# A change to a kernel

A Trainium2 kernel in Tile. Each change is traced through the code before it is run; then its result is given, and at the end why.

## The inputs

From the reference program:

~~~python
D_MODEL = 1024
BATCH = 1
SEQ = 512
DEPTH = 1
D_MIX = D_MODEL
DN_WIDTH = D_MIX // 2
DN_HEAD_K = 128
DN_HEAD_V = 128
DN_HEADS = DN_WIDTH // DN_HEAD_V
CONV_WIDTH = 4
CHUNK = 64
DF_WIDTH = D_MIX - DN_WIDTH
DF_HEAD_QK = 64
DF_HEAD_V = 2 * DF_HEAD_QK
DF_HEADS = DF_WIDTH // DF_HEAD_V
Q_BLOCK = 128
EPS = 1e-6
DN_QK = DN_HEADS * DN_HEAD_K
DN_V = DN_HEADS * DN_HEAD_V
DF_QK = DF_HEADS * 2 * DF_HEAD_QK
DF_V = DF_HEADS * DF_HEAD_V
COL_SIZES = (DN_QK, DN_QK, DN_V, DN_V, DN_HEADS, DN_HEADS, DF_QK, DF_QK, DF_V, DF_V)
IN_COLS = sum(COL_SIZES)
COL_OFFSETS = tuple(int(o) for o in np.cumsum(COL_SIZES)[:-1])
N_META = 16
D_FF = 2816
RET_HEADS = 4
RET_DK = 256
RET_DV = 512
RET_CHUNK = 128
ATT_HEADS = 8
ATT_DH = 128
IDX_HEADS = 8
IDX_DH = 64
TOPK_MAX = 256
DSA_QBLOCK = 32
ROPE_THETA = 10000.0
RET_QK = RET_HEADS * RET_DK
RET_V = RET_HEADS * RET_DV
ATT_W = ATT_HEADS * ATT_DH
IDX_Q = IDX_HEADS * IDX_DH
D_IN = sum(IN_SPLITS)
_drawn_inputs = setup_inputs
def setup_inputs(seed=0):
    out = dict(first_inputs(seed))
    for name, value in second_inputs(seed + 1).items():
        if name != "x":
            out[name + "_2"] = value
    return out
def setup_inputs(seed=0):
    import zlib
    import numpy as np
    out = dict(_drawn_inputs(seed))
    spreads = {}
    factors = {'q_gain': 2.765,
     'k_gain': 3.041,
     'lambda_q1': 8.0,
     'lambda_k1': 8.0,
     'lambda_k2': 21.64,
     'df_out_gain': 2.93,
     'ffn1_norm_2': 5.893,
     'mix_norm_2': 4.23,
     'ffn2_norm_2': 7.811,
     'final_norm_2': 8.269,
     'lambda_q2': 3.98}
    for name, (base, spread) in spreads.items():
        noise = np.random.default_rng([zlib.crc32(name.encode()), seed]).standard_normal(out[name].shape)
        drawn = base * np.exp(spread * noise) if base else spread * noise
        out[name] = __import__('jax').numpy.asarray(drawn.astype(out[name].dtype))
    for name, factor in factors.items():
        out[name] = (out[name] * factor).astype(out[name].dtype)
    return out
~~~

## The kernel

This version passes the check below. Parts that the changes do not touch are left out, as marked.

~~~python
import math
from contextlib import ExitStack
import numpy as np
import concourse.bass as bass
import concourse.tile as tile
from concourse import mybir
from concourse._compat import with_exitstack
F32 = mybir.dt.float32
F32R = mybir.dt.float32r
AF = mybir.ActivationFunctionType
OP = mybir.AluOpType
AX = mybir.AxisListType
AFTER = mybir.DependencyInfo(mybir.DependencyClass.Sync, mybir.DependencyReason.DATA)
D = 1024
KB = 8
S = 512
NM = 16
T = S + NM
XW = 576
PLAIN = 3
FB = 8
EPS = 1e-6
LAMBDA_INIT = 0.8 - 0.6 * math.exp(-0.3 * 0)
FF = 2816
NEG = -1e30
GONE = -3e38
RH, RDK, RDV = 4, 256, 512
AH, DH = 8, 128
IH, IDH = 8, 64
TOPK = 128
IDX_SCALE = (IDH ** -0.5) * (IH ** -0.5)
# ... lines 32 to 37 left out
IN_OFF = {}
# ... lines 39 to 70 left out
def tiled(w, cols):
    k, n = w.shape[0] // 128, len(cols)
    out = np.empty((n, 128, k, 128), w.dtype)
    w3 = w.reshape(k, 128, -1)
    for i, c in enumerate(cols):
        out[i] = w3[:, :, c:c + 128].transpose(1, 0, 2)
    return out
# ... lines 78 to 123 left out
class Sides:
    def __init__(self):
        self.g = []
    def add(self, gen):
        e = [gen, 0]
        self.g.append(e)
        return e
    def tick(self):
        for e in list(self.g):
            if e[1] > 1:
                e[1] -= 1
                continue
            n = next(e[0], None)
            if n is None:
                self.g.remove(e)
            else:
                e[1] = n
    def drain(self, e=None):
        while (e in self.g) if e is not None else self.g:
            self.tick()
class Net:
    def __init__(self, ctx, tc, a):
        self.ctx, self.tc, self.nc, self.a = ctx, tc, tc.nc, a
        self.sides = Sides()
    def jobs(self, jobs):
        self.joblist = jobs
        self.j_dma = self.j_conv = self.k_conv = self.j_use = self.n_conv = self.n_use = 0
        self.p_dma = self.p_done = self.f_dma = self.f_done = 0
        self.raws, self.convd, self.wsums = {}, {}, {}
        self.bg, self.rate, self.due = iter(()), 0, 0
        self.kept = 0
        self.fpool = self.kslot = None
    def _dma(self, j):
        job = self.joblist[j]
        if job[0] == "f":
            t = self.fpool.tile([128, 4, 128], F32, name="fraw", tag="f4", bufs=FB)
            self.nc.sync.dma_start(t, self.quarter(*job[1]))
            self.f_dma += 1
        else:
            src, i, k0, nk = job
            t = self.wpool.tile([128, nk, src.shape[3]], F32, name="wraw", tag="wraw", bufs=self.RAWB)
            self.nc.sync.dma_start(t, src[i, :, k0:k0 + nk, :])
            self.p_dma += 1
        self.raws[j] = t
    def quarter(self, n, f, x):
        if x in "gu":
            return self.a[f"{n}_{'gate' if x == 'g' else 'up'}"][f, :, 0:4, :]
        if x in "GU":
            return self.a[f"{n}_{'gate' if x == 'G' else 'up'}"][f, :, 4:8, :]
        i = f - PLAIN
        return self.wsums[n][i // 2][i % 2, int(x) - 1]
    def sum_weights(self, n):
        nc, a = self.nc, self.a
        nf = 22 - PLAIN
        out = self.wsums[n] = [self.dram.tile([min(2, nf - i), 4, 128, 4, 128], F32, name=f"ws{n}{i}")
                               for i in range(0, nf, 2)]
        rows = lambda x: x.rearrange("n p k c -> p n k c")
        yield
        def src(i, x):
            f = PLAIN + 2 * i
            o = 4 if x in "GU" else 0
            return a[n + ("_gate" if x in "gG" else "_up")][f:f + out[i].shape[0], :, o:o + 4, :]
        steps = (((0, "u"), (2, "g")), ((0, "U"), (2, "u")), ((1, 0),), ((1, "g"),), ((3, 1),), ((3, "G"),))
        for i0 in range(0, len(out), 2):
            for j, step in enumerate(steps):
                for i in range(i0, min(i0 + 2, len(out))):
                    for d, x in step:
                        y = out[i][:, x] if isinstance(x, int) else src(i, x)
                        kw = {"accum_op": OP.add} if j in (1, 3, 5) else {}
                        yield nc.gpsimd.dma_start(rows(out[i][:, d]), rows(y), **kw)
    def sums(self, n, rate, after):
        self.bg, self.rate, self.due = self.sum_weights(n), rate, -rate * after
        next(self.bg)
    def _split(self, j, x):
        n, ncol = x.shape[1:]
        if j < len(self.joblist) - self.kept:
            hi, lo = (self.wpool.tile([128, n, ncol], F32R, name=y, tag=y, bufs=self.CONVB) for y in ("whi", "wlo"))
        else:
            hi, lo = self.keep(n)
        self.split_ins = self.nc.scalar.copy(hi, x)
        self.nc.vector.tensor_sub(lo, x, hi.bitcast(F32))
        return hi, lo
    def keep(self, n):
        if self.kslot is None:
            self.kslot = self.fpool.tile([128, 32, 128], F32R, name="khi", tag="tlo", bufs=1), 0
        k, i = self.kslot
        self.kslot = k, i + 4
        return k[:, i:i + n, :], self.fpool.tile([128, 4, 128], F32R, name="klo", tag="f4", bufs=FB)[:, 0:n, :]
    def _conv(self):
# ... lines 213 to 223 left out
        if self.due >= 1:
            self.due -= 1
            ins = next(self.bg, None)
            if ins is not None:
                self.tc.add_manual_dep(ins.ins, self.split_ins.ins.name, AFTER, reason="spread over the stage")
# ... lines 229 to 236 left out
    def prefetch(self, most=None):
        n = len(self.joblist) if most is None else most
        while self.j_dma < n:
            if self.joblist[self.j_dma][0] == "f":
                if self.fpool is None or self.f_dma - self.f_done >= FB:
                    return
            elif self.p_dma - self.p_done >= self.RAWB:
                return
            self._dma(self.j_dma)
            self.j_dma += 1
    def chunks(self, j):
        return -(-self.joblist[j][3] // self.CK) if self.joblist[j][0] != "f" else 1
    def w(self):
        j = self.j_use
        self.prefetch()
        self.convert()
        self.j_use += 1
        self.n_use += self.chunks(j)
        return self.convd.pop(j)
    def convert(self, free=0):
        while self.j_conv < self.j_dma and self.n_conv < self.n_use + free + self.CONVB:
            self._conv()
    def mm3(self, ps, whi, wlo, xhi, xlo, start, stop, **kw):
        mm = self.nc.tensor.matmul
        mm(ps, whi, xhi, start=start, stop=False, **kw)
        mm(ps, whi, xlo, start=False, stop=False, **kw)
        mm(ps, wlo, xhi, start=False, stop=stop, **kw)
    def setup(self):
        nc, a, ctx, tc = self.nc, self.a, self.ctx, self.tc
        pool = self.pp = ctx.enter_context(tc.tile_pool(name="pers", bufs=1))
        self.dram = ctx.enter_context(tc.tile_pool(name="dram", bufs=1, space=bass.MemoryType.DRAM))
        self.wpool = ctx.enter_context(tc.tile_pool(name="wts", bufs=1))
        self.RAWB, self.CONVB, self.CK = 2, 5, 4
        self.hT = pool.tile([128, KB, T], F32, name="hT")
        pool.tile([128, 32], F32, name="pad0")
        self.xhi = pool.tile([128, KB, XW], F32R, name="xhi")
        self.xlo = pool.tile([128, KB, XW], F32R, name="xlo")
        self.x0 = XW - T
        self.rT = pool.tile([128, T], F32, name="rT")
        self.ssq = pool.tile([128, T], F32, name="ssq")
        pool.tile([128, 40], F32, name="pad1")
        self.cst = pool.tile([128, 258], F32, name="cst")
# ... lines 279 to 281 left out
        self.par = pool.tile([128, 92 + 8 + 256], F32, name="par")
        self.ones = pool.tile([128, 128], F32, name="ones")
        self.eps = pool.tile([128, 4], F32, name="eps")
# ... lines 285 to 293 left out
        nc.vector.memset(self.ones, 1.0)
        for i, v in enumerate((EPS, 64 * EPS, 128 * EPS, 1.0)):
            nc.vector.memset(self.eps[:, i:i + 1], v)
    def x(self, k, a, b):
        c = slice(self.x0 + a, self.x0 + b)
        return self.xhi[:, k, c], self.xlo[:, k, c]
    def prep(self, k, g, t0=0):
        self.split(k, g, t0)
        self.square(k, t0)
    def split(self, k, g, t0=0):
        nc = self.nc
        h, gc = self.hT[:, k, t0:T], self.gain[g][:, k:k + 1]
        hi, lo = self.x(k, t0, T)
        nc.scalar.activation(hi, h, AF.Copy, scale=gc)
        nc.vector.scalar_tensor_tensor(lo, h, gc, hi.bitcast(F32), op0=OP.mult, op1=OP.subtract)
    def square(self, k, t0=0):
        nc = self.nc
        h, ss = self.hT[:, k, t0:T], self.ssq[:, t0:T]
        if k == 0:
            nc.scalar.activation(ss, h, AF.Square)
        else:
            sq = self.wpool.tile([128, T], F32, name="sqp", tag="sqp", bufs=1)
            nc.scalar.activation(sq[:, t0:T], h, AF.Square)
            nc.vector.tensor_add(ss, ss, sq[:, t0:T])
    def inv_rms(self, banks, w, sq, d):
        nc = self.nc
        n = w * len(banks)
        c = 128 if n % 128 == 0 else 88
        rc = self.wpool.tile([128, 8], F32, name="rc", tag="rc", bufs=1)[0:c, 0:n // c]
        cols = banks[0][0:c, 0:n // c]
        for i in range(n // c):
            for j, s in enumerate(sq):
                nc.tensor.matmul(cols[:, i:i + 1], s[:, c * i:c * i + c], self.ones[:, 0:1],
                                 start=j == 0, stop=j == len(sq) - 1)
        nc.scalar.activation(rc, cols, AF.Sqrt, scale=1.0 / d, bias=self.eps[0:c, 0:1])
        nc.vector.reciprocal(rc, rc)
# ... lines 330 to 333 left out
    def rstd(self, banks, t0=0):
        w = (T - t0) // len(banks)
        self.inv_rms(banks, w, [self.ssq[:, t0:T]], D)
        for i, b in enumerate(banks):
            self.nc.scalar.copy(self.rT[:, t0 + w * i:t0 + w * i + w], b[:, 0:w])
    def block1(self):
        nc, a, tc = self.nc, self.a, self.tc
        V, A, P, G = nc.vector, nc.scalar, nc.tensor, nc.gpsimd
        es = ExitStack()
        with es:
            pool = es.enter_context(tc.tile_pool(name="b1", bufs=1))
            lam, gqk, gdn, gdf, neglam = (pool.tile([128, n], F32, name=f"lam{i}") for i, n in enumerate((2, 1, 1, 1, 1)))
            adt = self.par[:, 92:100]
            eps1, eps128, one = (self.eps[:, i:i + 1] for i in (0, 2, 3))
            dfmask = pool.tile([128, 512], F32, name="dfmask")
            cols = self.par
            rTb = self.rT[:, NM:T]
            def params():
                V.tensor_mul(gqk, cols[:, 90:91], cols[:, 91:92])
                V.tensor_scalar(gdn, cols[:, 88:89], 0.5, None, op0=OP.mult)
                V.tensor_scalar(gdf, cols[:, 89:90], 0.5 * (1.0 - LAMBDA_INIT), None, op0=OP.mult)
                lamv = self.par[:, 100:356].rearrange("p (a b) -> p a b", a=4)
                V.tensor_mul(lamv[:, 0::2, :], lamv[:, 0::2, :], lamv[:, 1::2, :])
                V.reduce_sum(lam, lamv[:, 0::2, :], axis=AX.X)
                A.activation(lam, lam, AF.Exp)
                V.scalar_tensor_tensor(neglam, lam[:, 1:2], -LAMBDA_INIT, lam[:, 0:1], op0=OP.add, op1=OP.subtract)
            pw = es.enter_context(tc.tile_pool(name="b1w", bufs=2))
            psm = es.enter_context(tc.tile_pool(name="b1ps", bufs=1, space=bass.MemoryType.PSUM))
            def pmain():
                return psm.tile([128, 512], F32, name="pm", tag="pm", bufs=2)
            def pdn():
                return psm.tile([128, 512], F32, name="pd", tag="pd", bufs=2)
            def pdf():
                return psm.tile([128, 512], F32, name="pf", tag="pf", bufs=2)
            def pft():
                return psm.tile([128, 512], F32, name="pt", tag="pt", bufs=1)
            def tdn():
                return pw.tile([128, 512], F32, name="td", tag="td", bufs=2)
            def te():
                return pw.tile([128, 512], F32, name="te", tag="te", bufs=2)
            def tdf():
                return pw.tile([128, 512], F32, name="tf", tag="tf", bufs=5)
            p4 = lambda t: t.rearrange("p (c x) -> p c x", c=4)
            slot = [pool.tile([128, 2048], F32, name=f"slot{i}", tag=f"slot{i}") for i in range(9)]
            AT, VB, KBE, QT, KDEC, MT, KT = (p4(t) for t in slot[:7])
            half = lambda i, j, w: slot[i][:, 1024 * j:1024 * j + 1024].rearrange("p (a b) -> p a b", b=w)
            RW = [p4(slot[7]), p4(slot[8])]
            FM, X = half(7, 0, 32)[0:64], half(7, 1, 32)[0:64]
# ... lines 382 to 384 left out
            ODN = VB
            mh, ml = [], []
            small = pool.tile([128, 320], F32, name="small")
            used = [0]
            def cols_(n):
                used[0] += n
                return small[:, used[0] - n:used[0]]
# ... lines 392 to 431 left out
            def conv(b, dst):
                xc = xcs.pop(b)
                cw = lambda j: cols[:, 40 + 12 * j + b:41 + 12 * j + b]
                cv = tdn()
                dst = cv if dst is None else dst
                V.tensor_scalar(cv, xc[:, 3:515], cw(3), None, op0=OP.mult)
                for j in (2, 1, 0):
                    V.scalar_tensor_tensor(cv, xc[:, j:j + 512], cw(j), cv, op0=OP.mult, op1=OP.add)
                A.activation(dst, cv, AF.Silu)
                return dst
            def dn_v():
                for h in range(4):
                    while ("dnv", h) not in ready or "kcol" not in ready:
                        yield 1
                    vT = conv(8 + h, None)
                    yield 3
                    p = pft()
                    for c in range(4):
                        P.transpose(p[:, 128 * c:128 * c + 128], vT[:, 128 * c:128 * c + 128], self.ident)
                    V.tensor_tensor(p4(VB[:, h, :]), p4(p), b3(beta[:, 4 * h:4 * h + 4]), op=OP.mult)
                    ready.add(("vb", h))
            def dn():
# ... lines 454 to 480 left out
                rT = pw.tile([64, 128], F32, name="rT", bufs=1)
                V.tensor_copy(rT, p[0:64, 0:128])
                rd = self.dram.tile([4, 4, 512], F32, name="rd")
                nc.sync.dma_start(rd.rearrange("a h (c t) -> (a h c) t", t=128), rT)
                def rload(h):
                    nc.sync.dma_start(RW[h % 2], bass.AP(tensor=rd.tensor, offset=rd.offset + 512 * h,
                                                         ap=[[0, 128], [2048, 4], [1, 512]]))
# ... lines 488 to 529 left out
                db = self.dram.tile([4, 16, 32, 32], F32, name="db")
# ... lines 531 to 535 left out
                tmp = pool.tile([64, 256], F32, name="tmpX")
# ... lines 537 to 544 left out
                dx = self.dram.tile([4, 16, 32, 32], F32, name="dx")
# ... lines 546 to 586 left out
                XT = MT4
# ... lines 588 to 612 left out
                U, WT = VB, KBE
                St = pool.tile([128, 4, 128], F32, name="St")
# ... lines 615 to 644 left out
                for l, ii in ((mh, (0, 2)), (ml, (5, 4))):
                    l += [pool.tile([128, 4, 512], F32R, name="mixed", tag=f"slot{i}") for i in ii]
# ... lines 647 to 653 left out
            def osum(po, o, r):
                j = pw.tile([128, 128], F32, name="sqj", tag="sqj", bufs=2)
                for h in range(4):
                    A.activation(j, po[:, h, :], AF.Square, accum_out=r[:, h:h + 1])
                A.copy(o, po)
            def rms(r):
                A.activation(r, r, AF.Sqrt, scale=1.0 / 128, bias=eps1)
                V.reciprocal(r, r)
            def gate_out(ps, on, r, gcol, z, hi, lo):
                V.tensor_tensor(on, on, r[:, :, None].to_broadcast([128, 4, 128]), op=OP.mult)
                yield 1
                p = p4(ps())
                for h in range(4):
                    P.transpose(p[:, h, :], on[:, h, :], self.ident)
                V.scalar_tensor_tensor(on, p, gcol, z, op0=OP.mult, op1=OP.mult)
                A.copy(hi, on)
                V.tensor_sub(lo, on, hi.bitcast(F32))
            dq, dk, dv = {}, {}, {}
            def df_prep():
                for h in range(4):
                    rdf = pw.tile([128, 16], F32, name="rdf", tag="rdf", bufs=2)
# ... lines 675 to 690 left out
                    rT = pw.tile([8, 128], F32, name="rTf", tag="rTf", bufs=1)
                    V.tensor_copy(rT, p[0:8, 0:128])
                    rd = self.dram.tile([2, 512], F32, name="rdfd", tag="rdfd", bufs=2)
                    nc.sync.dma_start(rd.rearrange("o (c t) -> (o c) t", t=128), rT)
                    krow = pw.tile([128, 512], F32, name="krow", tag="krow", bufs=1)
# ... lines 696 to 701 left out
                    for x, z in (("q", dq[h]), ("k", dk[h])):
                        hi, lo = (pw.tile([128, 512], F32R, name=f"df{x}{y}", tag=f"df{x}{y}", bufs=1) for y in "hl")
# ... lines 704 to 714 left out
                    dv[h] = pw.tile([128, 4, 128], F32, name="dfv", tag="dfv", bufs=2)
                    A.copy(dv[h], p4(p))
                    ready.add(("dfp", h))
            def pfn():
                return psm.tile([128, 512], F32, name="pn", tag="po", bufs=1)
            def df_units():
                prs, wTs, pos = {}, {}, {}
                units = [(h, i) for h in range(4) for i in range(4)]
                st = pw.tile([128, 16, 8], F32, name="stf", tag="stf", bufs=1)
# ... lines 724 to 738 left out
                def weights(h, i):
                    n = 128 * (i + 1)
                    s = st[:, 4 * h + i, :]
                    pr = prs[h, i]
                    V.reciprocal(s[:, 4:6], s[:, 4:6])
                    V.tensor_mul(s[:, 5:6], s[:, 5:6], neglam)
                    V.tensor_scalar(pr[1][:, 0:n], pr[1][:, 0:n], s[:, 5:6], None, op0=OP.mult)
                    V.scalar_tensor_tensor(pr[0][:, 0:n], pr[0][:, 0:n], s[:, 4:5], pr[1][:, 0:n],
                                           op0=OP.mult, op1=OP.add)
                def transposes(h, i):
                    n = 128 * (i + 1)
                    pr = prs.pop((h, i))
                    p = pft()
                    for j in range(i + 1):
                        P.transpose(p[:, 128 * j:128 * j + 128], pr[0][:, 128 * j:128 * j + 128], self.ident)
                    wT = wTs[h, i] = pw.tile([128, 512], F32, name="wT", tag="wT", bufs=2)
                    A.copy(wT[:, 0:n], p[:, 0:n])
                def values(h, i):
                    wT = wTs.pop((h, i))
                    if i == 0:
                        pos[h] = p4(pfn())
                    for j in range(i + 1):
                        P.matmul(pos[h][:, i, :], wT[:, 128 * j:128 * j + 128], dv[h][:, j, :],
                                 start=j == 0, stop=j == i)
                    if i == 3:
                        osum(pos.pop(h), p4(ODF[:, h, :]), fss[:, 4 * h:4 * h + 4])
# ... lines 765 to 789 left out
            sides.add(df_units())
            def proj(m=128, ps=pmain):
                hi, lo = self.w()
                p = ps()
                for k in range(KB):
                    self.mm3(p[0:m, :], hi[k], lo[k], *self.x(k, NM, T), k == 0, k == KB - 1)
                    if k % 2 and k < 7:
                        sides.tick()
                return p
# ... lines 799 to 809 left out
            for nme, b0 in (("dnk", 4), ("dnq", 0), ("dnv", 8)):
                for h in range(4):
                    p = proj(ps=pdf if b0 == 4 and h < 2 else pmain)
                    xc = pw.tile([128, 515], F32, name="xc", tag="xc", bufs=2)
                    V.memset(xc[:, 0:3], 0.0)
# ... lines 815 to 818 left out
            for h in range(4):
                for nme, dst in (("dfq", dq), ("dfk", dk), ("dfvT", dv)):
                    p = proj()
                    if dst is dv:
                        t = dst["T", h] = pw.tile([128, 515], F32, name="xc", tag="xc", bufs=2)[:, 0:512]
                    else:
                        t = dst[h] = pw.tile([128, 512], F32, name=nme, tag=nme, bufs=2)
# ... lines 826 to 828 left out
            for nme, zt in (("dnz", zdn), ("dfz", zdf)):
                for h in range(4):
# ... lines 831 to 833 left out
                    th = pw.tile([128, 515], F32, name="xc", tag="xc", bufs=2)[:, 0:512]
# ... lines 835 to 838 left out
            sides.drain()
            self.x0 = 0
            for m in range(KB):
                hi, lo = self.w()
                p = pmain()
                for k in range(KB):
                    self.mm3(p, hi[k], lo[k], mh[k // 4][:, k % 4, :], ml[k // 4][:, k % 4, :],
# ... lines 846 to 848 left out
    def open_psum(self):
        if not hasattr(self, "psum"):
            self.psum = self.ctx.enter_context(self.tc.tile_pool(name="ps", bufs=1, space=bass.MemoryType.PSUM))
    def pmain(self):
        return self.psum.tile([128, 2, 512], F32, name="pm", tag="pm", bufs=2)
    def psc(self):
        return self.psum.tile([128, 512], F32, name="sc", tag="sc", bufs=2)
    def pst(self):
        return self.psum.tile([128, 512], F32, name="st", tag="st", bufs=1)
    def pso(self):
        return self.psum.tile([128, 512], F32, name="so", tag="so", bufs=1)
    def ffn(self, t0, done, split=KB, half_done=None):
        nc, tc = self.nc, self.tc
        V, A, P, G = nc.vector, nc.scalar, nc.tensor, nc.gpsimd
# ... lines 863 to 867 left out
        with tc.tile_pool(name="ff", bufs=1) as pool:
            r = self.rT[:, t0:T]
            def psum():
                c = 512 - parts[0][1]
                return self.pmain().rearrange("p a b -> p (a b)")[:, c:c + n]
            def product(p, hi, lo, x, k0, k1, first, last):
                for k in range(k0, k1):
                    for c, w in parts:
                        self.mm3(p[:, c:c + w], hi[k - k0], lo[k - k0], *x(k, c, c + w),
                                 first and k == k0, last and k == k1 - 1)
                    if k % 4 == 3:
                        sides.tick()
            xs = lambda k, u, v: self.x(k, t0 + u, t0 + v)
            pool.tile([128, 40 if n > 512 else 88], F32, name="pad")
            ahi = pool.tile([128, 11, n], F32R, name="ahi")
            alo = pool.tile([128, 11, n], F32R, name="alo")
            as_ = lambda k, u, v: (ahi[:, k, u:v], alo[:, k, u:v])
            thi = pool.tile([128, 4, 4, h], F32R, name="thi", tag="thi", bufs=1)
            tlo = pool.tile([128, 4, 4, h], F32R, name="tlo", tag="tlo", bufs=1)
            rh = pool.tile([128, n], F32, name="rh")
            self.fpool = pool
            def sums():
                hT, gc = self.hT, self.gain[1 if t0 == 0 else 3]
                for k in range(4):
                    y1, y2 = (pool.tile([128, n], F32, name="y", tag="y", bufs=2) for _ in range(2))
                    for y, kk in ((y1, k), (y2, k + 4)):
                        A.activation(y, hT[:, kk, t0:T], AF.Copy, scale=gc[:, kk:kk + 1])
                    yield 1
                    q = pool.tile([128, 4, h], F32, name="q", tag="q", bufs=1)
                    b11, b12, b21, b22 = y1[:, 0:h], y1[:, h:n], y2[:, 0:h], y2[:, h:n]
                    V.tensor_sub(q[:, 0], b11, b12)
                    V.tensor_sub(q[:, 2], b22, b12)
                    yield 1
                    V.scalar_tensor_tensor(q[:, 1], q[:, 0], -1.0, b22, op0=OP.mult, op1=OP.subtract)
                    V.scalar_tensor_tensor(q[:, 3], q[:, 1], -1.0, b21, op0=OP.mult, op1=OP.subtract)
                    yield 1
                    for u in (0, 2):
                        A.copy(thi[:, u:u + 2, k, :], q[:, u:u + 2])
                        V.tensor_sub(tlo[:, u:u + 2, k, :], q[:, u:u + 2], thi[:, u:u + 2, k, :].bitcast(F32))
                        yield 1
            def gated(f, u):
                A.copy(ahi[:, f, 0:n], u)
                V.tensor_sub(alo[:, f, 0:n], u, ahi[:, f, 0:n].bitcast(F32))
            def temp(x):
                return pool.tile([128, n], F32, name=x, tag=x, bufs=2)
            b11 = lambda k: self.x(k, t0, t0 + h)
            b21 = lambda k: self.x(k + 4, t0, t0 + h)
            b22 = lambda k: self.x(k + 4, t0 + h, T)
            t = lambda i: lambda k: (thi[:, i, k, :], tlo[:, i, k, :])
            def part(p, x, first=False, last=False):
                whi, wlo = self.w()
                for k in range(4):
                    for i, (y, z) in enumerate(((whi, 0), (whi, 1), (wlo, 0))):
                        ins = P.matmul(p, y[k], x(k)[z], start=first and k == i == 0, stop=last and k == 3 and i == 2,
                                       skip_group_check=True)
                        if k == i == 0:
                            tc.keep_in_program_order(ins)
            def pairs(f0, f1):
                def begin():
                    px = self.pmain()[:, 0, 0:h]
                    part(px, b11, first=True)
                    c1 = pool.tile([128, h], F32, name="c1", tag="c1", bufs=2)
                    A.copy(c1, px)
                    return px, c1
                def end(f, px, u, g):
                    part(px, t(3), last=True)
                    V.scalar_tensor_tensor(u[:, 0:h], px, -1.0, g[:, 0:h], op0=OP.mult, op1=OP.mult)
                    gated(f % 11, u)
                left = None
                nxt = begin()
                for f in range(f0, f1):
                    px, c1 = nxt
                    py = (self.pst, self.pso)[f % 2]()[:, 0:h]
                    pz = self.psc()[:, 0:h]
                    c2, c5 = (pool.tile([128, h], F32, name=x, tag=x, bufs=2) for x in ("c2", "c5"))
                    g, u = temp("g"), temp("u")
                    part(py, t(0), first=True)
                    A.copy(c5, py)
                    if left:
                        end(*left)
                    part(px, t(1))
                    A.copy(c2, px)
                    part(pz, b21, first=True, last=True)
                    V.tensor_add(g[:, 0:h], pz, c1)
                    part(py, b22, last=True)
                    V.tensor_add(g[:, h:n], py, c2)
                    V.tensor_mul(g, g, r)
                    A.activation(g, g, AF.Silu)
                    part(px, t(2))
                    V.tensor_add(u[:, h:n], px, c5)
                    V.scalar_tensor_tensor(u[:, h:n], u[:, h:n], -1.0, g[:, h:n], op0=OP.mult, op1=OP.mult)
                    left = f, px, u, g
                    if f + 1 < f1:
                        nxt = begin()
                end(*left)
            made = None
            for half in range(2):
                for f in range(11 * half, 11 * half + 11):
# ... lines 966 to 973 left out
                    if f == 0:
                        self.rstd([self.psc() for _ in range(2 if n > 512 else 1)], t0)
                        V.tensor_scalar(rh, r, 0.5, None, op0=OP.mult)
                        made = sides.add(sums())
# ... lines 978 to 985 left out
                for m in range(split if half else KB):
# ... lines 987 to 990 left out
                    product(p, hi, lo, as_, 6, 11, False, True)
                    if half and m == 0:
                        self.x0 = XW - T
                    y = temp("u")
                    V.tensor_mul(y, p, rh)
# ... lines 996 to 998 left out
            if split < KB:
                ws = [[x + y for x, y in zip(self.w(), self.w())] for m in range(split, KB)]
                for c in (slice(0, n // 2), slice(n // 2, n)):
                    x = slice(t0 + c.start, t0 + c.stop)
                    for m in range(split, KB):
# ... lines 1004 to 1010 left out
                        done(m, x)
                    half_done(x, self.psc())
            self.fpool = None
    def mixer(self):
        nc, a, tc = self.nc, self.a, self.tc
        V, A, P, G = nc.vector, nc.scalar, nc.tensor, nc.gpsimd
        sides = self.sides
        es = ExitStack()
        pool = es.enter_context(tc.tile_pool(name="mx", bufs=1))
        self.open_psum()
        pmain, psc, pst, pso = self.pmain, self.psc, self.pst, self.pso
        ident, r = self.ident, self.rT
        p4 = lambda t: t.rearrange("p (c x) -> p c x", c=4)
        def pmain1():
            return pmain()[:, 0, :]
        def table(i, tag):
            t = pool.tile([128, 2, T], F32, name="rope", tag=tag)
            nc.sync.dma_start(t, a["rope"][:, 2 * i:2 * i + 2, :])
            return t
        def scaled(t):
            for i in range(2):
                V.tensor_mul(t[:, i, :], t[:, i, :], r)
            return t
        nb = [NM + 128 * (i + 1) for i in range(4)]
        ball = pool.tile([128, sum(nb)], F32, name="bias")
        bias = [ball[:, sum(nb[:i]):sum(nb[:i + 1])] for i in range(4)]
        yr = pool.tile([128, KB, S], F32, name="yr")
        diag = pool.tile([128, 128], F32, name="diag")
# ... lines 1039 to 1041 left out
        def temp():
            return pool.tile([128, T], F32, name="rot", tag="rot", bufs=2)
        def proj(t0, m=128):
# ... lines 1045 to 1059 left out
        def split(hi, lo, x):
            A.copy(hi, x)
            V.tensor_sub(lo, x, hi.bitcast(F32))
        def rotate(dst, p, tab, t, half):
            tmp = temp()[:, 0:T - t]
            n = p.shape[0]
            V.tensor_mul(dst, p, tab[0:n, 0, t:T])
            for b in range(0, n, 2 * half):
                for i, o in ((b, b + half), (b + half, b)):
                    V.tensor_mul(tmp[o:o + half], p[i:i + half], tab[i:i + half, 1, t:T])
            V.tensor_add(dst, dst, tmp[0:n])
        qt0 = NM + 128
        iwT, relb = yr[:, 4, 0:384], [yr[:, 5, :], yr[:, 6, :]]
        iwN = pool.tile([128, 3, 8], F32, name="iwN")
        def index_keys(p, ikh, ikl):
            ik = yr[:, 3, :]
            rotate(ik[0:64], p[0:64], itab, NM, 32)
            V.scalar_tensor_tensor(iwT[64:72], p[64:72, 128:S], IDX_SCALE, r[64:72, qt0:T], op0=OP.mult, op1=OP.mult)
            A.copy(ik[64:128], ik[0:64])
            split(ikh, ikl, p4(ik))
        def indexer(iqh, iql, ikh, ikl):
# ... lines 1081 to 1107 left out
            for i in range(1, 4):
                acc = bias[i][:, NM:]
                for _ in range(TOPK // 8):
                    m8 = pool.tile([128, 8], F32, name="m8", tag="m8", bufs=2)
# ... lines 1112 to 1116 left out
        KJ = [(128 * j, min(128, T - 128 * j), max(0, 128 * j - NM)) for j in range(5)]
        OFF = [0, 512, 912, 0, 144]
        Q3 = KJ[3][2]
        K3 = KJ[3][0]
        def head_ret(h, pr, st):
# ... lines 1122 to 1161 left out
            for b in range(4):
# ... lines 1163 to 1174 left out
                else:
                    sq = pr.tile([128, S], F32, name="sqy", tag="sqy", bufs=1)
# ... lines 1177 to 1192 left out
        def ret_qk(h, pr):
            st = sts[h] = {}
            st["dec"] = pr.tile([128, T], F32, name="dec", tag="dec")
            for x, n in (("q", S), ("k", 384)):
                for y in "hl":
                    st[x + y] = [pr.tile([128, n], F32R, name=f"r{x}{y}{i}", tag=f"r{x}{y}{i}") for i in range(2)]
                st[x + "3"] = pr.tile([128, 2, 144], F32, name=f"r{x}3", tag=f"r{x}3")
            for x, t in (("q", NM), ("k", 0)):
                raw = []
                for i in range(2):
                    p = proj(t)
                    z = pr.tile([128, T], F32, name="raw", tag="raw", bufs=4)[:, 0:T - t]
# ... lines 1205 to 1224 left out
        def ret_vg(h, pr):
            st = sts[h]
            st["vh"] = pr.tile([128, 3, RDV], F32R, name="vh", tag="vh")
            st["vl"] = pr.tile([128, 3, RDV], F32R, name="vl", tag="vl")
            st["v3"] = pr.tile([128, 2, RDV], F32, name="v3", tag="v3")
            st["ATh"] = pr.tile([128, 1184], F32R, name="ATh", tag="ATh")
            st["ATl"] = pr.tile([128, 1184], F32R, name="ATl", tag="ATl")
            st["AT3"] = pr.tile([128, 160], F32, name="AT3", tag="AT3")
            st["y"] = pr.tile([128, 4, S], F32, name="y", tag="y")
            st["ss"] = pr.tile([128, S], F32, name="ss", tag="ss")
            st["yhi"] = pr.tile([128, 4, S], F32R, name="yhi", tag="yhi")
            st["ylo"] = pr.tile([128, 4, S], F32R, name="ylo", tag="ylo")
            sides.add(head_ret(h, pr, st))
            for b in range(4):
                p = proj(0)
                x = st["vT", b] = pr.tile([128, T], F32, name="raw", tag="raw", bufs=4)
# ... lines 1241 to 1243 left out
            for b in range(4):
                p = proj(NM)
                g = st["g", b] = pr.tile([128, S], F32, name="g", tag="g", bufs=2)
# ... lines 1247 to 1255 left out
        def ret_out(h):
            st = sts.pop(h)
            for m in range(KB):
                hi, lo = self.w()
                p = pmain1()
                for k in range(4):
                    self.mm3(p, hi[k], lo[k], st["yhi"][:, k, :], st["ylo"][:, k, :], k == 0, k == 3)
                if h == 0:
                    A.copy(yr[:, m, :], p)
                else:
                    V.tensor_add(yr[:, m, :], yr[:, m, :], p)
                sides.tick()
        scale = DH ** -0.5
        def attention(pd, hd, yahi, yalo):
            prs = {}
            turn = [0]
            def pst():
                turn[0] ^= 1
                return (self.pst, self.pso)[turn[0]]()
            units = [(h, i) for h in range(AH) for i in range(4)]
            def values_in(h):
# ... lines 1277 to 1280 left out
                d["vh"], d["vl"] = (pd.tile([128, 4, 128], F32R, name=f"v{x}", tag=f"v{x}") for x in "hl")
# ... lines 1282 to 1284 left out
                vm = d["vm"] = pd.tile([80, 128], F32R, name="vm", tag="vm", bufs=2)
# ... lines 1286 to 1290 left out
                d["PTh"], d["PTl"] = (pd.tile([128, 4, S], F32R, name=f"PT{x}", tag=f"PT{x}") for x in "hl")
                d["PM"] = pd.tile([80, S], F32R, name="PM", tag="PM", bufs=2)
                G.memset(d["PM"].bitcast(F32), 0.0)
            def scores(h, i):
                d = hd[h]
                n = nb[i]
                pr = prs[h, i] = pd.tile([128, T], F32, name="pr", tag="pr", bufs=3)
                s = pd.tile([128, 4], F32, name="rs", tag="rs", bufs=4)
# ... lines 1299 to 1311 left out
            def transposes(h, i):
# ... lines 1313 to 1320 left out
                PM = d["PM"]
# ... lines 1322 to 1324 left out
            def values(h):
                d = hd.pop(h)
                o = psc()
                P.matmul(o, d["vm"], d["PM"], start=True, stop=False)
                for j in range(4):
                    x = slice(128 * j, S)
                    self.mm3(o[:, x], d["vh"][:, j, :], d["vl"][:, j, :], d["PTh"][:, j, x], d["PTl"][:, j, x],
                             False, j == 3)
                split(yahi[:, h, :], yalo[:, h, :], o)
# ... lines 1334 to 1348 left out
        def att_v(h):
            d = hd[h] = {}
            p = proj(0)
            d["vT"] = pool.tile([128, T], F32, name="av", tag="av")
            V.tensor_mul(d["vT"], p, r)
            sides.tick()
        def att_qk(h, pd):
            for x, t in (("q", NM), ("k", 0)):
                p = proj(t)
                z = pd.tile([128, T], F32, name="pr", tag="pr", bufs=3)[:, 0:T - t]
                rotate(z, p, atab, t, 64)
                hd[h][x + "h"], hd[h][x + "l"] = (
                    pd.tile([128, T - t], F32R, name=f"a{x}{y}", tag=f"a{x}{y}", bufs=2) for y in "hl")
                split(hd[h][x + "h"], hd[h][x + "l"], z)
                sides.tick()
            ready.add(("av", h))
        hd = {}
        self.rstd([psc(), psc()])
        rtab, itab = table(0, "rope0"), table(2, "rope1")
        with tc.tile_pool(name="ret", bufs=1) as pr:
            ret_qk(0, pr)
            ih, il = (pr.tile([128, 4, S], F32R, name=f"i{x}", tag="yhi" if x == "h" else "ylo") for x in "hl")
# ... lines 1371 to 1390 left out
        pool2 = es.enter_context(tc.tile_pool(name="mg", bufs=1))
        pool2.tile([128, 16], F32, name="padm")
        yahi = pool2.tile([128, AH, S], F32R, name="yahi")
        yalo = pool2.tile([128, AH, S], F32R, name="yalo")
        inner = ExitStack()
        pd = inner.enter_context(tc.tile_pool(name="dsa", bufs=1))
# ... lines 1397 to 1403 left out
        for m in range(KB):
            p = proj(NM)
            g = pd.tile([128, T], F32, name="pr", tag="pr", bufs=3)[:, 0:S]
# ... lines 1407 to 1412 left out
        pd = es.enter_context(tc.tile_pool(name="mg2", bufs=1))
        mhi = pd.tile([128, KB, S], F32R, name="mhi")
        mlo = pd.tile([128, KB, S], F32R, name="mlo")
        for m in range(KB):
            p = proj(NM)
            g = pd.tile([128, S], F32, name="g", tag="g", bufs=2)
# ... lines 1419 to 1436 left out
    def final(self, out):
        nc, tc = self.nc, self.tc
        V, A, P = nc.vector, nc.scalar, nc.tensor
        dummy = self.eps[:, 3:4]
        with tc.tile_pool(name="fin", bufs=1) as pool:
            hgs = []
            ss, late = self.ssq, pool.tile([128, T], F32, name="sq7")
            rc = pool.tile([128, S // 2], F32, name="rcol")
            self.kept = 4
            def done(m, x):
                if not hgs:
                    hgs.append(self.fpool.tile([128, KB, S], F32, name="hg", tag="thi", bufs=1))
                h = self.hT[:, m, x]
                g = hgs[0][:, m, x.start - NM:x.stop - NM]
                if m == 0:
                    A.activation(ss[:, x], h, AF.Square)
                    A.activation(dummy, ss[:, NM:NM + 1], AF.Sqrt)
                elif m < KB - 1:
                    sq = self.wpool.tile([128, T], F32, name="sqp", tag="sqp", bufs=1)
                    A.activation(sq[:, x], h, AF.Square)
                    V.tensor_add(ss[:, x], ss[:, x], sq[:, x])
                else:
                    A.activation(late[:, x], h, AF.Square)
                A.activation(g, h, AF.Copy, scale=self.gain[4][:, m:m + 1])
            def half_done(x, p):
                p = p[:, 0:S // 2]
                self.inv_rms([p], S // 2, [ss[:, x], late[:, x]], D)
                A.copy(rc, p)
                hg, y = hgs[0], slice(x.start - NM, x.stop - NM)
                for m in range(KB):
                    o = hg[:, m, y]
                    if m in (2, 5):
                        nc.gpsimd.tensor_mul(o, o, rc)
                    else:
                        V.tensor_mul(o, o, p)
                    if m % 2 == 0 or m == KB - 1:
                        k = max(m - 1, 0) if m % 2 == 0 else m
                        (nc.scalar if m % 4 == 2 else nc.sync).dma_start(
                            out[:, k:m + 1, y], hg[:, k:m + 1, y])
            self.ffn(NM, done, KB - 2, half_done)
def jobs(a):
# ... lines 1478 to 1511 left out
def kernel_body(ctx: ExitStack, tc: tile.TileContext, a, out):
    net = Net(ctx, tc, a)
    net.jobs(jobs(a))
    net.setup()
    net.sums("ffn1", 0.8, 42)
    net.block1()
    net.rate = 0.36
    net.ffn(0, lambda m, x: net.prep(m, 2))
    net.sums("ffn2", 0.36, 34)
    net.mixer()
    net.final(out)
def kernel(**inputs):
# ... lines 1524 to 1528 left out
    args = {n: nc.dram_tensor(f"in_{n}", v.shape, mybir.dt.from_np(v.dtype), kind="ExternalInput").ap()
            for n, v in arrays.items()}
    out = nc.dram_tensor("out_0_dram", (128, KB, S), F32, kind="ExternalOutput").ap()
# ... lines 1532 to 1537 left out
~~~

## The check

Each version is built for the chip and then run in the instruction-level simulator with its race detector on. The run must end, and the outputs must be finite and agree with the reference within bounds. A version can fail by a data race, a semaphore race, a deadlock, NaN or inf, wrong values, a read of memory that it has not written, or a refusal by the build. The simulator fills memory that was never written with NaN and refuses most reads of bytes that still belong to an earlier tile. Tile gives a tile its slot at its first write; tiles of one tag take their slots in the order in which the code first writes them, while other ready work may be reordered; a deadlock over slots is found when the kernel is built.

## Change 1, to the kernel above

~~~diff
--- before.py
+++ after.py
@@ -269,8 +269,8 @@
         self.RAWB, self.CONVB, self.CK = 2, 5, 4
         self.hT = pool.tile([128, KB, T], F32, name="hT")
         pool.tile([128, 32], F32, name="pad0")
-        self.xhi = pool.tile([128, KB, XW], F32R, name="xhi")
-        self.xlo = pool.tile([128, KB, XW], F32R, name="xlo")
+        self.xx = pool.tile([128, 2, KB, XW], F32R, name="xx")
+        self.xhi, self.xlo = self.xx[:, 0], self.xx[:, 1]
         self.x0 = XW - T
         self.rT = pool.tile([128, T], F32, name="rT")
         self.ssq = pool.tile([128, T], F32, name="ssq")
@@ -882,8 +882,9 @@
             ahi = pool.tile([128, 11, n], F32R, name="ahi")
             alo = pool.tile([128, 11, n], F32R, name="alo")
             as_ = lambda k, u, v: (ahi[:, k, u:v], alo[:, k, u:v])
-            thi = pool.tile([128, 4, 4, h], F32R, name="thi", tag="thi", bufs=1)
-            tlo = pool.tile([128, 4, 4, h], F32R, name="tlo", tag="tlo", bufs=1)
+            tt = pool.tile([128, 4, 4, 2, h], F32R, name="tt", tag="tt", bufs=1)
+            thi, tlo = tt[:, :, :, 0, :], tt[:, :, :, 1, :]
+            wide = 2 * h <= 512
             rh = pool.tile([128, n], F32, name="rh")
             self.fpool = pool
             def sums():
@@ -910,36 +911,52 @@
                 V.tensor_sub(alo[:, f, 0:n], u, ahi[:, f, 0:n].bitcast(F32))
             def temp(x):
                 return pool.tile([128, n], F32, name=x, tag=x, bufs=2)
-            b11 = lambda k: self.x(k, t0, t0 + h)
-            b21 = lambda k: self.x(k + 4, t0, t0 + h)
-            b22 = lambda k: self.x(k + 4, t0 + h, T)
-            t = lambda i: lambda k: (thi[:, i, k, :], tlo[:, i, k, :])
+            def xq(row, c):
+                def get(k):
+                    a = self.x0 + t0 + c * h
+                    x = self.xx[:, :, k + row, a:a + h]
+                    return x if wide else (x[:, 0], x[:, 1])
+                return get
+            b11, b21, b22 = xq(0, 0), xq(4, 0), xq(4, 1)
+            t = lambda i: lambda k: tt[:, i, k] if wide else (thi[:, i, k, :], tlo[:, i, k, :])
+            hw = 2 * h if wide else h
+            two = lambda v: v.rearrange("p (a b) -> p a b", a=2)
             def part(p, x, first=False, last=False):
                 whi, wlo = self.w()
                 for k in range(4):
-                    for i, (y, z) in enumerate(((whi, 0), (whi, 1), (wlo, 0))):
-                        ins = P.matmul(p, y[k], x(k)[z], start=first and k == i == 0, stop=last and k == 3 and i == 2,
+                    z = x(k)
+                    if wide:
+                        mms = ((two(p), whi, z), (p[:, 0:h], wlo, z[:, 0]))
+                    else:
+                        mms = ((p, whi, z[0]), (p, whi, z[1]), (p, wlo, z[0]))
+                    for i, (o, y, v) in enumerate(mms):
+                        ins = P.matmul(o, y[k], v, start=first and k == i == 0, stop=last and k == 3 and i == len(mms) - 1,
                                        skip_group_check=True)
                         if k == i == 0:
                             tc.keep_in_program_order(ins)
             def pairs(f0, f1):
                 def begin():
-                    px = self.pmain()[:, 0, 0:h]
+                    px = self.pmain()[:, 0, 0:hw]
                     part(px, b11, first=True)
-                    c1 = pool.tile([128, h], F32, name="c1", tag="c1", bufs=2)
+                    c1 = pool.tile([128, hw], F32, name="c1", tag="c1", bufs=2)
                     A.copy(c1, px)
                     return px, c1
                 def end(f, px, u, g):
                     part(px, t(3), last=True)
-                    V.scalar_tensor_tensor(u[:, 0:h], px, -1.0, g[:, 0:h], op0=OP.mult, op1=OP.mult)
+                    if wide:
+                        A.copy(u[:, 0:h], px[:, h:hw])
+                        V.tensor_add(u[:, 0:h], px[:, 0:h], u[:, 0:h])
+                        V.scalar_tensor_tensor(u[:, 0:h], u[:, 0:h], -1.0, g[:, 0:h], op0=OP.mult, op1=OP.mult)
+                    else:
+                        V.scalar_tensor_tensor(u[:, 0:h], px, -1.0, g[:, 0:h], op0=OP.mult, op1=OP.mult)
                     gated(f % 11, u)
                 left = None
                 nxt = begin()
                 for f in range(f0, f1):
                     px, c1 = nxt
-                    py = (self.pst, self.pso)[f % 2]()[:, 0:h]
-                    pz = self.psc()[:, 0:h]
-                    c2, c5 = (pool.tile([128, h], F32, name=x, tag=x, bufs=2) for x in ("c2", "c5"))
+                    py = (self.pst, self.pso)[f % 2]()[:, 0:hw]
+                    pz = self.psc()[:, 0:hw]
+                    c2, c5 = (pool.tile([128, hw], F32, name=x, tag=x, bufs=2) for x in ("c2", "c5"))
                     g, u = temp("g"), temp("u")
                     part(py, t(0), first=True)
                     A.copy(c5, py)
@@ -948,13 +965,25 @@
                     part(px, t(1))
                     A.copy(c2, px)
                     part(pz, b21, first=True, last=True)
-                    V.tensor_add(g[:, 0:h], pz, c1)
+                    if wide:
+                        V.tensor_add(c1, pz, c1)
+                    else:
+                        V.tensor_add(g[:, 0:h], pz, c1)
                     part(py, b22, last=True)
-                    V.tensor_add(g[:, h:n], py, c2)
+                    if wide:
+                        V.tensor_add(g[:, 0:h], c1[:, 0:h], c1[:, h:hw])
+                        V.tensor_add(c2, py, c2)
+                        V.tensor_add(g[:, h:n], c2[:, 0:h], c2[:, h:hw])
+                    else:
+                        V.tensor_add(g[:, h:n], py, c2)
                     V.tensor_mul(g, g, r)
                     A.activation(g, g, AF.Silu)
                     part(px, t(2))
-                    V.tensor_add(u[:, h:n], px, c5)
+                    if wide:
+                        V.tensor_add(c5, px, c5)
+                        V.tensor_add(u[:, h:n], c5[:, 0:h], c5[:, h:hw])
+                    else:
+                        V.tensor_add(u[:, h:n], px, c5)
                     V.scalar_tensor_tensor(u[:, h:n], u[:, h:n], -1.0, g[:, h:n], op0=OP.mult, op1=OP.mult)
                     left = f, px, u, g
                     if f + 1 < f1:
@@ -1445,7 +1474,7 @@
             self.kept = 4
             def done(m, x):
                 if not hgs:
-                    hgs.append(self.fpool.tile([128, KB, S], F32, name="hg", tag="thi", bufs=1))
+                    hgs.append(self.fpool.tile([128, 2, KB, S], F32, name="hg", tag="tt", bufs=1)[:, 0])
                 h = self.hT[:, m, x]
                 g = hgs[0][:, m, x.start - NM:x.stop - NM]
                 if m == 0:
~~~

### Trace

**Step 1. The diff, hunk by hunk.**
- `setup`: `xhi` and `xlo` become two halves of one tile `xx` of `[128, 2, 8, 576]`, in pool `pers`.
- `ffn`: tags "thi" and "tlo" disappear there. One tile "tt" of `[128, 4, 4, 2, h]` takes their place, and `wide = 2 * h <= 512`.
- `xq`, `t`, `two`, `part`: the wide path issues two matmuls per k, one of 2 × h columns and one of h columns.
- `begin`, `end`, the loop of `pairs`: PSUM slices and `c1`, `c2`, `c5` become `hw` wide. Extra adds fold the two halves.
- `done`: `hg` becomes `[128, 2, 8, 512]` on tag "tt", and only half 0 is used.

**Step 2. Which stage is wide?** The line defining `n` and `h` is left out. `r = self.rT[:, t0:T]` multiplies tiles of width `n`, so n = 528 for `net.ffn(0, ...)` and 512 for `self.ffn(NM, ...)`. `V.tensor_sub(q[:, 0], b11, b12)`, with slices `0:h` and `h:n`, gives h = n/2, so 264 and 256. Twice 264 is 528, so the first stage keeps the old path. Twice 256 is 512, so the second is wide.

**Step 3. Are the x operands the same bytes?** `self.xhi, self.xlo = self.xx[:, 0], self.xx[:, 1]`, and `split` writes through them by way of `self.x`. `xq` reads `self.xx[:, :, k + row, a:a + h]` with a = x0 + t0 + c·h. For b22 that is row k+4 and column x0 + 16 + 256, running to x0 + 528, exactly the old slice `t0 + h` to T. The partitions come from dim 0, and the later dims step 4608 and 1 elements within the row of 9216. The reads name written bytes.

**Step 4. Does the wide matmul fit a bank and accumulate correctly?** `two(p)` is `[128, 2, 256]`, 512 fp32, one 2 KiB bank. The Trainium skill's PSUM page limits one matmul to one bank, and this meets it. On the first trip, k = 0 and i = 0 has start and covers all 512 columns. Then `p[:, 0:h]` accumulates `wlo` times `z[:, 0]`. Columns 0:256 hold hi·hi + lo·hi and columns 256:512 hold hi·lo. At k = 3 the last matmul is i = 1, matching `len(mms) - 1`. No column is read before its first write.

**Step 5. Does the folding preserve the algebra?** For px, `c1` copies both halves after b11, `c2` copies them after `t(1)`, and `t(2)` and `t(3)` then accumulate. The gate's first half is `V.tensor_add(c1, pz, c1)` followed by the sum of c1's halves, and its second half is likewise from `c2` and py. `c5` holds py after `t(0)` and is added to px after `t(2)`. In `end`, `A.copy(u[:, 0:h], px[:, h:hw])` and the next add restore the full product before the multiplication by −g. Each stage is linear, so the sums equal the old ones. Each VectorE instruction has at most one PSUM tensor input. The arithmetic closes for the first f of `pairs`, a middle f and the last.

**Step 6. Who else used the removed tags?** `hg` moves from "thi" to "tt": 2·8·512·4 = 32768 B, equal to `tt` at 4·4·2·256·4 = 32768 B. `keep`, which no hunk alters, still says `self.fpool.tile([128, 32, 128], F32R, name="khi", tag="tlo", bufs=1)`. Before, that shared the slot of `tlo`, 4·4·256·4 = 16384 B, the same as 32·128·4. Now nothing else in the pool has tag "tlo". `self.kept = 4` in `final` makes `_split` call `keep` for the last four jobs, so the second stage's pool gains a separate 16384 B slot. Does it fit?

**Step 7. Bytes per partition in the second FFN, printed tiles only.**
- `pers`: hT 16896, pad0 128, xx 36864, rT 2112, ssq 2112, pad1 160, cst 1032, par 1424, ones 512, eps 16: 61256.
- `wts`: whi and wlo 2·5·2048 = 20480, sqp 2112, rc 32. For wraw, two buffers of 8·128·4 if a job carries 8 blocks: 8192. Total 30816.
- `fin`: sq7 2112, rcol 1024: 3136.
- `ff` after: pad 352, ahi and alo 45056, tt 32768, rh 2048, f4 8·2048 = 16384, y 4096, q 4096, c1/c2/c5 3·2·2048 = 12288, g and u 8192, khi 16384: 141664.

The sum is 236872 B.

**Step 8. Against the limit.** The SBUF page of the Trainium skill gives 224 KiB active, 229376 B, with about 208 KiB (212992 B) usable after descriptor scratch. The old sum is 236872 − 16384 − 6144 = 214344 B, 1352 B over that approximate usable figure although the old version builds. Job sizes are left out, so the assumed wraw of 8 blocks may be too large: 6-block jobs give 6144 B and an old sum of 212296. Under either reading the new sum, 236872 or 234824, exceeds even the full 229376 B, with no scratch deducted. Four-block jobs would still give 232776. Left-out tiles in these pools could only add. The 22528 B of growth cannot fit.

**Step 9. Can a slot be shared after all?** Slots are shared by tag within a pool. `khi` and `tt` have different tags, and `y`, `q` and the `c` tags keep theirs in the same open pool. `hg` holds tag "tt" while the kept weights are in use, and its unused second half is not offered to `khi`. Nothing printed returns the space.

**Step 10. Remaining places.** The narrow path keeps the old three matmuls and widths, and in the first stage `kept` is 0, so "tlo" is never requested there. The first stage's "tt" is 4·4·2·264·4 = 33792 B, the old pair's total.

**Step 11. Weighing.** The dataflow and operands of the wide path hold up. The orphaned "tlo" tag in `keep`, together with the doubled c buffers, overfills SBUF in the second FFN on every schedule, and that is met while the kernel is built. The forecast is a refusal for lack of space.

Verdict before the run: the build refuses it (chance of passing: 4 in 100).

### Result

The version was refused by the build.

~~~text
ValueError: Not enough space for pool "ff" with 138.34375 kb per partition, max_allocated=0 in MemoryType.SB. There was 126.8125 kb per partition left
  Pool allocated at kernel.py:868
  line 1562, in kernel: kernel_body(tc, args, out)
~~~

## Trying a fix

Steps 6 to 8 found this fault. The message's 138.34375 kb are step 7's 141664 B for "ff", of which `khi` on the orphaned tag "tlo" takes 16384. The 126.8125 kb left are 129856 B, so 11808 B are missing. Half 1 of `hg`'s tile is unused and holds exactly 16384 B.

~~~diff
--- before.py
+++ after.py
@@ -204,10 +204,13 @@
         self.nc.vector.tensor_sub(lo, x, hi.bitcast(F32))
         return hi, lo
+    def tail(self):
+        if self.kslot is None:
+            self.kslot = self.fpool.tile([128, 2, KB, S], F32R, name="hk", tag="tt", bufs=1), 0
+        return self.kslot
     def keep(self, n):
-        if self.kslot is None:
-            self.kslot = self.fpool.tile([128, 32, 128], F32R, name="khi", tag="tlo", bufs=1), 0
-        k, i = self.kslot
-        self.kslot = k, i + 4
-        return k[:, i:i + n, :], self.fpool.tile([128, 4, 128], F32R, name="klo", tag="f4", bufs=FB)[:, 0:n, :]
+        t, i = self.tail()
+        self.kslot = t, i + 1
+        k = t[:, 1, i, :].rearrange("p (c x) -> p c x", c=4)
+        return k[:, 0:n, :], self.fpool.tile([128, 4, 128], F32R, name="klo", tag="f4", bufs=FB)[:, 0:n, :]
     def _conv(self):
         j, k = self.j_conv, self.k_conv
@@ -1475,5 +1478,5 @@
             def done(m, x):
                 if not hgs:
-                    hgs.append(self.fpool.tile([128, 2, KB, S], F32, name="hg", tag="tt", bufs=1)[:, 0])
+                    hgs.append(self.tail()[0][:, 0].bitcast(F32))
                 h = self.hT[:, m, x]
                 g = hgs[0][:, m, x.start - NM:x.stop - NM]
~~~

`keep` and `done` now share one tile on "tt", whichever asks first, with `khi` in half 1 and `hg` in half 0. Pool "ff" falls to 125280 B, 4576 below the space left. Each kept chunk takes one row of 512, and eight rows match the old 32 blocks. The remaining risk is a fault in the wide matmuls that the refusal hid, or the view of `hg` through a bitcast; both follow forms used elsewhere. Chance of passing: 84 in 100.

The patched version was refused by the build.

~~~text
DOES NOT COMPILE: [INTERNAL_ERROR] [NCC_INLA001] Unhandled exception with message: === BIR verification failed ===
Reason: Instruction output is consumed by FP32r matmult I-19772 but is not rounded to FP32r
Instruction: I-19451
Opcode: Activation
Instruction Source: (Activation: I-19451)Source Kernel "kernel:"File "kernel.py",line 1492
Output index: 0
Argument AP:
Access Pattern: [[8192,128],[1,512]]
Offset: 0
Memory Location: {hk_19448}@SB<0,144896>(128x32768)#Internal DebugInfo: <hk_19448||[128, 2, 8, 512]>
[cut]
~~~

### A second try, on top of the first

The run shows the space cured, but the first patch fell short. The named output is the Activation into `hk` at offset 0, 512 wide: `done` writing `g` of m = 0 as F32 through the bitcast. The matmuls read `hk`'s other half as FP32r, so the verifier likely judges a tile as a whole. Rounding `hg` would alter the output, so `hg` and the kept weights need separate tiles. `hg` returns to an F32 tile on "tt". The kept `khi` chunks, two per job over four jobs, are eight of 4·128·4 = 2048 B. After the last `end(*left)`, tags "y", "c1", "c2" and "c5" are dead, with two buffers each of 512·4 = 2048 B: eight slots. `klo` already reuses "f4" this way.

~~~diff
--- before.py
+++ after.py
@@ -204,12 +204,8 @@
         self.nc.vector.tensor_sub(lo, x, hi.bitcast(F32))
         return hi, lo
-    def tail(self):
-        if self.kslot is None:
-            self.kslot = self.fpool.tile([128, 2, KB, S], F32R, name="hk", tag="tt", bufs=1), 0
-        return self.kslot
     def keep(self, n):
-        t, i = self.tail()
-        self.kslot = t, i + 1
-        k = t[:, 1, i, :].rearrange("p (c x) -> p c x", c=4)
+        i = self.kslot or 0
+        self.kslot = i + 1
+        k = self.fpool.tile([128, 4, 128], F32R, name="khi", tag=("y", "c1", "c2", "c5")[i // 2], bufs=2)
         return k[:, 0:n, :], self.fpool.tile([128, 4, 128], F32R, name="klo", tag="f4", bufs=FB)[:, 0:n, :]
     def _conv(self):
@@ -1478,5 +1474,5 @@
             def done(m, x):
                 if not hgs:
-                    hgs.append(self.tail()[0][:, 0].bitcast(F32))
+                    hgs.append(self.fpool.tile([128, KB, S], F32, name="hg", tag="tt", bufs=1))
                 h = self.hT[:, m, x]
                 g = hgs[0][:, m, x.start - NM:x.stop - NM]
~~~

Every tile read as FP32r by the kept matmuls is now written only as F32R, and `hg` is a pure F32 tile. The pool stays at 125280 B, since all eight chunks use existing slots. At most two chunks fall on each tag, so no kept tile waits for another. The printed lookahead keeps their first writes behind the last pair. What remains is a fault in the wide path that the build has not yet reached. Chance of passing: 86 in 100.

The patched version passed the check.

The run confirms that the patched version builds and passes the simulator; it was not run on a chip. The patch cures the fault and keeps the wide path whole. Half of the "tt" slot stays idle under `hg`. "Two per job over four jobs" rests partly on the left-out `jobs`, though the old tile's 32 blocks, four per call, also give eight. That the kept chunks are first written after the last pair also rests on the job order and on lines of `ffn` that are left out; the pass fits it. That the verifier judges whole tiles remains a reading that the pass fits.

## Why change 1 failed

The rule that decides the case is that tiles share slots by tag within a pool; it comes from the language's pool description. Before the change the second FFN's pool was 119136 B, with 10720 B to spare, because `khi` reused the 16384 B of `tlo`. A slot of its own overruns that room; the 6144 B added by the wide `c1`, `c2` and `c5` alone would not.

The refusal of the first patch has a rule of its own, from its message: an Activation output that an FP32r matmul consumes has to be rounded to FP32r. The change had kept it, with `khi` and `hg` as separate tiles; the first patch joined them.

On a chip. The build refuses this version, so no program exists and nothing reaches a chip.

The trace in hindsight. Step 6 decided it, with the count of `ff` in step 7, and both hold. Step 2 inferred n and h from lines partly left out; the exact match of that count supports h = 256. Step 8 rested on a guessed `wraw` size and the page's approximate 208 KiB, and left the old sum "1352 B over" it unresolved. The first result settles the doubt, since the old pool fits the room left. By step 7's count, 95208 B outside `ff` plus 129856 B is 225064 B, above that page figure, so the message and the approximate figure do not agree on that count. Step 9 found no sharing in the code as written; the patched version supplies it by giving `khi` tags whose earlier tiles are finished.

To carry over. When a change merges or renames tiles that share slots by tag, look for every other request that uses the old tag, including those in untouched helpers such as `keep`, and add its bytes as a separate slot. When a repair shares space again, the slot may be shared by tag, but do not join into one tile data that FP32r matmuls read and results that other instructions write as unrounded F32.
